# A change to a kernel

A Trainium2 kernel in Tile. Each change is traced through the code before it is run; then its result is given, and at the end why.

## The inputs

From the reference program:

~~~python
D_MODEL = 1024
BATCH = 1
SEQ = 1024
DEPTH = 1
DEC_BATCH = 8
DEC_SEQ = 16
PAST_LEN = 128
CHUNK = 64
LEFT_CHUNKS = 8
ATTN_REACH = LEFT_CHUNKS * CHUNK
N_HEADS_A = 8
HEAD_DIM_A = 64
D_A = N_HEADS_A * HEAD_DIM_A
REL_CLIP = 128
N_REL = 2 * REL_CLIP + 1
MLP_CHUNK = 128
N_GROUPS_B = 4
D_B = 512
GROUP_DIM_B = D_B // N_GROUPS_B
D_FF = ((8 * D_MODEL // 3 + 255) // 256) * 256
CONV_W = 3
N_BRANCH = 2
D_IN = 3 * D_A + 2 * D_B + N_BRANCH * D_MODEL
EPS = 1e-6
kernel_name = 'streaming_band_attn_spatial_gating_convffn'
_first_inputs = setup_inputs
_narrow_inputs = setup_inputs
~~~

The reference program's inputs, by name, type and shape:

~~~text
x_prompt: float32 [1, 1024, 1024]
x_sample: float32 [8, 16, 1024]
cache_attn_k: float32 [1, 8, 128, 8, 64]
cache_attn_v: float32 [1, 8, 128, 8, 64]
cache_ffn_conv: float32 [1, 8, 2, 2816]
c_prompt: float32 [1, 1024]
c_sample: float32 [8, 1024]
norm1_g: float32 [1, 1024]
norm2_g: float32 [1, 1024]
w_ada: float32 [1, 1024, 6144]
b_ada: float32 [1, 6144]
w_in: float32 [1, 1024, 4608]
q_norm_g: float32 [1, 64]
k_norm_g: float32 [1, 64]
rel_bias: float32 [1, 8, 257]
v_norm_g: float32 [1, 512]
w_spatial: float32 [1, 4, 128, 128]
b_spatial: float32 [1, 4, 128]
w_out_a: float32 [1, 512, 1024]
w_out_b: float32 [1, 512, 1024]
w_out: float32 [1, 1024, 1024]
w_ffn_in: float32 [1, 1024, 5632]
ffn_conv_w: float32 [1, 3, 2816]
ffn_conv_b: float32 [1, 2816]
w_ffn_out: float32 [1, 2816, 1024]
~~~

## The kernel

This version passes the check below. Parts that the changes do not touch are left out, as marked.

~~~python
from contextlib import ExitStack
from itertools import zip_longest
import concourse.bass as bass
import concourse.tile as tile
from concourse import mybir
from concourse._compat import with_exitstack
from concourse.masks import make_identity
F32 = mybir.dt.float32
F32R = mybir.dt.float32r
AF = mybir.ActivationFunctionType
ALU = mybir.AluOpType
AX = mybir.AxisListType
P = 128
D = 1024
KD = D // P
SEQ = 1024
NTP = SEQ // P
NT = NTP + 1
TOK = NT * P
CH = 384
NC = TOK // CH
QB = TOK // 4
DB, DS = 8, 16
H, DH = 8, 64
DA = H * DH
NPAIR = H // 2
NREL = 257
BAND = 640
DFF = 2816
NF = DFF // P
EPS = 1e-6
NEG = -1.0e30
@with_exitstack
def tile_layer(ctx: ExitStack, tc: tile.TileContext, io):
# ... lines 35 to 37 left out
    const = ctx.enter_context(tc.tile_pool(name="const", bufs=1))
    xp = ctx.enter_context(tc.tile_pool(name="xp", bufs=1))
    wp = ctx.enter_context(tc.tile_pool(name="wp", bufs=9))
    wst = ctx.enter_context(tc.tile_pool(name="wst", bufs=5))
    slot = ctx.enter_context(tc.tile_pool(name="slot", bufs=14))
    psums = ctx.enter_context(ExitStack())
    banks = {}
    def psum_phase(mm, tp, s):
        psums.close()
        pl = psums.enter_context(tc.tile_pool(name=f"psum{mm}{tp}{s}", bufs=1, space=bass.MemoryType.PSUM))
        banks.update(pool=pl, mm=mm, tp=tp, s=s)
    psum_phase(3, 3, 1)
    dram = ctx.enter_context(tc.tile_pool(name="dram", bufs=1, space=bass.MemoryType.DRAM))
    def dap(t, off, ap):
        return bass.AP(tensor=t.tensor, offset=t.offset + off, ap=ap)
    def stile(n, name, dt=F32):
        t = slot.tile([P, 1152], dt, tag="s", name=name)
        return t[:, :n]
    def mmps(name, n=512):
        return banks["pool"].tile([P, 512], F32, tag="mm", name=name, bufs=banks["mm"])[:, :n]
    def tpps(name, n=512):
        return banks["pool"].tile([P, 512], F32, tag="tp", name=name, bufs=banks["tp"])[:, :n]
    def sps2(name):
        return banks["pool"].tile([P, 2, 512], F32, tag="s", name=name, bufs=banks["s"])
    def split(hi, lo, src, eng=None):
        act.activation(hi, src, AF.Copy)
        (eng or dve).tensor_tensor(lo, src, hi.bitcast(F32), ALU.subtract)
    def load_w(src, shape, name, eng=None):
        n = 1
        for s in shape:
            n *= s
        st = wst.tile([P, 512], F32, tag="wst", name=f"{name}s")
        dst = st[:, :n]
        if len(shape) == 2:
            dst = dst.rearrange("p (a b) -> p a b", a=shape[0])
        if len(shape) == 3:
            dst = dst.rearrange("p (c a b) -> p c a b", c=shape[0], a=shape[1])
            for i in range(shape[0]):
                sp.dma_start(dst[:, i], src[:, i])
        else:
            sp.dma_start(dst, src)
        w = wp.tile([P, 2, 512], F32R, tag="w", name=name)
        split(w[:, 0, :n], w[:, 1, :n], st[:, :n], eng)
        return w
    def mm3(ps, pairs):
        n = len(pairs)
        for i, (ah, al, bh, bl) in enumerate(pairs):
            pe.matmul(ps, lhsT=ah, rhs=bh, start=(i == 0), stop=False)
            pe.matmul(ps, lhsT=ah, rhs=bl, start=False, stop=False)
            pe.matmul(ps, lhsT=al, rhs=bh, start=False, stop=(i == n - 1))
    def mm_tok(ps, xT, w, t, n):
        c, o = divmod(t * P, CH)
        hi, lo = xT[0][c], xT[1][c]
        mm3(ps, [(hi[:, k, o:o + P], lo[:, k, o:o + P], w[k][:, 0, :n], w[k][:, 1, :n]) for k in range(len(w))])
    def mm_feat(ps, xT, w, o, c):
        hi, lo = xT[0][c], xT[1][c]
        mm3(ps, [(w[k][:, 0, o:o + P], w[k][:, 1, o:o + P], hi[:, k, :], lo[:, k, :]) for k in range(len(w))])
    def new_xT(name):
        return [[xp.tile([P, KD, CH], F32R, tag=f"x{a}{c}", name=f"{name}{a}{c}") for c in range(NC)] for a in range(2)]
    ident = const.tile([P, P], F32, name="ident")
    make_identity(nc, ident)
    mhalf = const.tile([P, 4], F32, name="mhalf")
    pool.memset(mhalf, -0.5)
    def rstd_of(ss, n, width, pl, name):
        r = pl.tile([P, n], F32, tag=f"rs{n}", name=name, bufs=3)
        pool.tensor_scalar(r, ss, 1.0 / width, EPS, ALU.mult, ALU.add)
        pool.tensor_tensor(r, r, mhalf[:, 0:n], ALU.pow)
        return r
    NPAR = 2 * KD + KD + KD + 4 * NF + 1
    parT = const.tile([P, P], F32, name="parT")
    G2 = const.tile([P, KD, 9], F32, name="G2")
    S2 = const.tile([P, KD, 9], F32, name="S2")
    ada_d = dram.tile([3, P, 512], F32, name="ada_d")
    mb_d = dram.tile([KD, P, TOK], F32, name="mb_d")
    ga_d = dram.tile([KD, P, TOK], F32, name="ga_d")
    x1_d = dram.tile([TOK, D], F32, name="x1_d")
    aT_d = [dram.tile([P, TOK], F32, name=f"aT_d{f}") for f in range(NF)]
    rel_d = dram.tile([H, 512], F32, name="rel_d")
    relx_d = dram.tile([H, P, 512], F32, name="relx_d")
    x_p = io["x_prompt"].rearrange("b s d -> (b s) d")
    x_s = io["x_sample"].rearrange("b s d -> (b s) d")
    def xrows(t):
        return x_p[t * P:(t + 1) * P, :] if t < NTP else x_s
    w_in = io["w_in"][0]
    w_ada = io["w_ada"][0]
    cond = ctx_h.enter_context(tc.tile_pool(name="cond", bufs=1))
    cT = cond.tile([P, KD, 32], F32, name="cT")
    bp = ctx_h.enter_context(tc.tile_pool(name="bp", bufs=1))
    G1 = bp.tile([P, KD, 9], F32, name="G1")
    S1 = bp.tile([P, KD, 9], F32, name="S1")
    craw = stile(D, "craw")
    parr = cond.tile([P, P], F32, name="parr")
# ... lines 130 to 132 left out
    def load_x(c):
        buf = xp.tile([P, 3, D], F32, tag=f"x{c}2", name=f"xin{c}") if c < 2 else None
        for t in range(3 * c, 3 * c + 3):
            xts[t] = stile(D, f"x{t}") if buf is None else buf[:, t - 3 * c, :]
            sp.dma_start(xts[t], xrows(t))
            little()
            yield
    small = []
    def little():
        if small:
            sp.dma_start(*small.pop(0))
    def feat_rows(t):
        return t.rearrange("o (f p) -> (o f) p", p=P)
# ... lines 146 to 153 left out
    def load_ada(q):
        for u in (0, 2, 1, 3):
            dst = stile(D, f"adaw0_{q}_{u}").rearrange("p (k n) -> p k n", k=4)
            c0 = (u // 2) * D + q * 256
            r0 = (u % 2) * 512
            sp.dma_start(dst, w_ada[r0:r0 + 512, c0:c0 + 256].rearrange("(k r) n -> r k n", k=4))
            little()
            ada_u[q, u] = dst
            yield
    def both(*gens):
        for _ in zip_longest(*gens):
            pass
    both(load_ada(0), load_x(0))
    def load_block(src, n0, n, name, nk=KD, eng=None):
        return [load_w(src[k * P:(k + 1) * P, n0:n0 + n], [n], f"{name}_{k}", eng) for k in range(nk)]
    def load_pairs(src, n0, name, nk=KD):
        w = []
        for k in range(0, nk, 2):
            t = load_w(src[k * P:(k + 2) * P, n0:n0 + 256].rearrange("(k r) n -> r k n", k=2), [2, 256], f"{name}_{k}")
            w += [t[:, :, 0:256], t[:, :, 256:512]]
        return w
# ... lines 175 to 181 left out
    def normalise(xt, pl, jk, nm):
        ss = pl.tile([P, 1], F32, tag="ss", name=f"{nm}ss", bufs=4)
        act.activation(jk, xt, AF.Square, accum_out=ss)
        r = rstd_of(ss, 1, D, pl, f"{nm}r")
        dve.tensor_scalar(xt, xt, r, None, ALU.mult)
    def transpose_k(c, k, xs, nm):
        ps = tpps(f"{nm}ps{c}_{k}", CH)
        for i in range(3):
            pe.transpose(ps[:, i * P:(i + 1) * P], xs[i][:, k * P:(k + 1) * P], ident)
        return ps
    def modulate(xT, c, k, x, G, S, pl, nm, tag="modt", bufs=3):
        npr = CH if c < NC - 1 else CH - P
        t = pl.tile([P, CH], F32, tag=tag, name=f"{nm}t{c}_{k}", bufs=bufs)
# ... lines 195 to 221 left out
    def ada_T(sb, g):
        pst = tpps(f"adat{g}")
        for b in range(4):
            pe.transpose(pst[:, b * P:(b + 1) * P], sb[:, b * P:(b + 1) * P], ident)
        return pst.rearrange("p (b j r) -> p j b r", b=4, j=4)
    def bc9(v):
        return v.unsqueeze(2).to_broadcast([P, KD, 9])
    h1T = new_xT("h1T")
    wv = []
    NE = 5
    vbps = [mmps(f"vbps{t}") for t in range(3)]
    jps = sps2("jps").rearrange("p a b -> p (a b)")
    def mm_tok_k(ps, xT, w, t, k, n):
        c, o = divmod(t * P, CH)
        ah, al = xT[0][c][:, k, o:o + P], xT[1][c][:, k, o:o + P]
        pe.matmul(ps, lhsT=ah, rhs=w[:, 0, :n], start=(k == 0), stop=False)
        pe.matmul(ps, lhsT=ah, rhs=w[:, 1, :n], start=False, stop=False)
        pe.matmul(ps, lhsT=al, rhs=w[:, 0, :n], start=False, stop=(k == KD - 1))
    def vb_early(q, c):
        for k in (2 * q, 2 * q + 1):
            for t in range(3 * c, min(3 * c + 3, NE)):
                mm_tok_k(vbps[t], h1T, wv[k], t, k, 512)
    def load_wv(q):
        for k in (2 * q, 2 * q + 1):
            wv.append(load_w(w_in[k * P:(k + 1) * P, 2048:2560], [512], f"wv_{k}", pool))
    def ada_mm(q):
        ps = tpps(f"adaps0_{q}", P)
        for k in range(KD):
            for j in range(4):
                pe.matmul(ps[32 * j:32 * j + 32, :], lhsT=cT[:, k, :], rhs=ada_u[q, 2 * (j // 2) + k // 4][:, k % 4, (j % 2) * P:(j % 2 + 1) * P], start=(k == 0), stop=(k == KD - 1))
        return ps
    def shift_scale(q, ps):
        sb = bp.tile([P, P], F32, tag="adasb", name=f"adasb0_{q}", bufs=2)
        dve.tensor_copy(sb, ps)
        pst = tpps(f"adat0_{q}", P)
        pe.transpose(pst, sb, ident)
        pv = pst.rearrange("p (j r) -> p j r", j=4)
        qs = slice(2 * q, 2 * q + 2)
        def per_feature(v):
            return v[:, qs].unsqueeze(2).to_broadcast([P, 2, 9])
        dve.tensor_tensor(G1[:, qs, :], pv[:, 2:4, 0:9], per_feature(adab[:, KD:]), ALU.add)
        dve.tensor_tensor(G1[:, qs, :], G1[:, qs, :], per_feature(n1g), ALU.mult)
        dve.tensor_tensor(S1[:, qs, :], pv[:, 0:2, 0:9], per_feature(adab[:, 0:KD]), ALU.add)
    def modulate_q(c, q):
        for k in (2 * q, 2 * q + 1):
            modulate(h1T, c, k, xk[c][k], G1, S1, bp, "h1")
    xk = []
    ps0 = ada_mm(0)
# ... lines 270 to 272 left out
    adab = parT[:, 0:2 * KD]
    dve.tensor_scalar(adab[:, KD:], adab[:, KD:], 1.0, None, ALU.add)
    n1g = parT[:, 2 * KD:3 * KD]
    n2g = parT[:, 3 * KD:4 * KD]
    convw = parT[:, 4 * KD:4 * KD + 3 * NF].rearrange("p (j f) -> p j f", j=3)
    convb = parT[:, 4 * KD + 3 * NF:NPAR - 1]
    qgc = const.tile([P, 1], F32, name="qgc")
    dve.tensor_scalar(qgc, parT[:, NPAR - 1:NPAR], DH ** -0.5, None, ALU.mult)
    shift_scale(0, ps0)
    load_wv(0)
    both(load_ada(1))
    load_wv(1)
    both(load_x(1))
    xk.append(early_chunk(0))
    modulate_q(0, 0)
    vb_early(0, 0)
# ... lines 289 to 292 left out
    vb_early(1, 0)
    xk.append(early_chunk(1))
    both(load_ada(3))
    load_wv(3)
# ... lines 297 to 307 left out
    def ada_rest():
        for g in (1, 2):
# ... lines 310 to 321 left out
            sb = stile(512, f"adasb{g}")
            dve.tensor_tensor(sb, ps, bt, ALU.add)
            sp.dma_start(ada_d[g], sb)
            av = ada_T(sb, g)
            for j in range(2):
                if g == 1:
                    dve.tensor_copy(S2[:, 4 * j:4 * j + 4, :], av[:, 2 + j, :, 0:9])
                else:
                    dve.tensor_scalar(G2[:, 4 * j:4 * j + 4, :], av[:, j, :, 0:9], 1.0, None, ALU.add)
            if g == 2:
                dve.tensor_tensor(G2, G2, bc9(n2g), ALU.mult)
            yield
    ada_steps = ada_rest()
    if True:
        vg = bp.tile([P, 512], F32, name="vg")
        sp.dma_start(vg, dap(io["v_norm_g"], 0, [[0, P], [1, 512]]))
        bsp = bp.tile([P, 4, P], F32, name="bsp")
# ... lines 339 to 341 left out
        wsT = bp.tile([P, 4, P], F32, name="wsT")
# ... lines 343 to 345 left out
        dve.tensor_copy(wsT, ps.rearrange("p (g t) -> p g t", g=4))
        pool.affine_select(wsT, wsT, pattern=[[0, 4], [1, P]], compare_op=ALU.is_ge, fill=0.0, base=0, channel_multiplier=-1)
        wss = bp.tile([P, 4, P], F32, name="wss")
        pool.memset(wss, 0.0)
# ... lines 350 to 352 left out
        def mix_tile(t, vn):
            ws = wsT if t < NTP else wss
            mp = tpps(f"mixps{t}")
            for g in range(4):
                pe.matmul(mp[:, g * P:(g + 1) * P], lhsT=vn[:, g * P:(g + 1) * P], rhs=ws[:, g, :], start=True, stop=True)
            for g in range(4):
                md, ms, bs = mix[g][:, t * P:(t + 1) * P], mp[:, g * P:(g + 1) * P], bsp[:, g, :]
                if t == NTP:
                    md, ms = md.rearrange("p (b s) -> p b s", b=DB), ms.rearrange("p (b s) -> p b s", b=DB)
                    bs = bsp[:, g, 0:DS].unsqueeze(1).to_broadcast([P, DB, DS])
                dve.tensor_tensor(md, ms, bs, ALU.add)
        pmix = None
        both(load_x(2))
        junk = stile(D, "junk")
        for i in range(6, 9):
            normalise(xts[i], bp, junk, f"x{i}")
        for k in range(KD):
            ps = transpose_k(2, k, [xts[i] for i in range(6, 9)], "h1")
            modulate(h1T, 2, k, ps, G1, S1, bp, "h1")
        for t in range(NT):
            if t < NE:
                ps = vbps[t]
            else:
                ps = mmps(f"vbps{t}")
                mm_tok(ps, h1T, wv, t, 512)
            gv = bp.tile([P, 512], F32, tag="gv", name=f"gv{t}", bufs=2)
            act.activation(gv, ps, AF.Gelu_apprx_tanh)
            vn = bp.tile([P, 512], F32, tag="vn", name=f"vn{t}", bufs=2)
            ss = bp.tile([P, 1], F32, tag="ss", name=f"vss{t}", bufs=4)
# ... lines 382 to 391 left out
        for g in range(4):
# ... lines 393 to 395 left out
            for c in range(NC):
# ... lines 397 to 399 left out
                u = bp.tile([P, 512], F32, tag="gv", name=f"u{g}_{c}", bufs=2)[:, :CH]
                act.activation(u, ps, AF.Gelu_apprx_tanh)
                dve.tensor_tensor(u, u, mix[g][:, cs], ALU.mult)
                split(oh[:, cs], ol[:, cs], u)
            obT[0].append(oh)
            obT[1].append(ol)
        relt = stile(D, "relt")
        relr, rele = relt[0:H, 512:512 + NREL], relt[0:H, 0:512]
# ... lines 408 to 415 left out
        for blk in range(4):
            wg = load_pairs(w_in, 3584 + 256 * blk, f"wgb{blk}")
            sgs = []
            for i in range(2):
                sg = stile(TOK, f"sgb{blk}_{i}")
                for c in range(NC):
# ... lines 422 to 424 left out
                    if c != 1:
                        next(ada_steps, None)
                sgs.append(sg)
            wb = load_pairs(w_b, 256 * blk, f"wob{blk}", nk=4)
            for i in range(2):
# ... lines 430 to 439 left out
    with tc.tile_pool(name="atp", bufs=1) as atp:
        kg = atp.tile([P, DH], F32, name="kg")
# ... lines 442 to 447 left out
        def out_rows(new, cached, t, c0, n):
            if t < NTP:
                return io[new].rearrange("o b s h d -> (o b s) (h d)")[(t - 4) * P:(t - 3) * P, c0:c0 + n]
            return io[cached].rearrange("o b s h d -> (o b s) (h d)")[:, c0:c0 + n]
        def project_v(g):
            w = load_pairs(w_in, 2 * DA + 256 * g, f"wval{g}")
            if g:
                vs.extend(stile(SEQ, f"v{p}").rearrange("p (t n) -> p t n", t=NTP) for p in (2, 3))
            for t in range(NT):
                ps = mmps(f"vps{g}_{t}", 2 * P)
                mm_tok(ps, h1T, w, t, 2 * P)
                if t == NTP:
                    vd = sv[:, 256 * g:256 * (g + 1)]
                    act.activation(vd, ps, AF.Copy)
                    sp.dma_start(out_rows("o_vp", "o_vs", t, 256 * g, 256), vd)
                else:
                    for i in range(2):
                        vd = vs[2 * g + i][:, t, :]
# ... lines 466 to 469 left out
        def project_qk(p):
# ... lines 471 to 477 left out
            def finish(t, qk):
# ... lines 479 to 481 left out
                kt = tp[:, P:2 * P]
                made.add((p, t))
                if t == NTP:
                    act.activation(sqT[:, p, :], tp[:, 0:P], AF.Copy, scale=qgc)
# ... lines 486 to 495 left out
            for t in range(NT):
                ps = mmps(f"qkps{p}_{t}", 2 * P)
                mm_tok(ps, h1T, w, t, 2 * P)
                qk = atp.tile([P, 2 * P], F32, tag="qk", name=f"qk{p}_{t}", bufs=3)
                act.activation(qk, ps, AF.Square)
                ss = atp.tile([P, 4], F32, tag="ss4", name=f"ss{p}_{t}", bufs=3)
                dve.tensor_reduce(ss, qk.rearrange("p (a d) -> p a d", a=4), AX.X, ALU.add)
                r = rstd_of(ss, 4, DH, atp, f"qr{p}_{t}")
                dve.tensor_tensor(qk.rearrange("p (a d) -> p a d", a=4), ps.rearrange("p (a d) -> p a d", a=4), r.unsqueeze(2).to_broadcast([P, 4, DH]), ALU.mult)
                kv = qk[:, P:2 * P].rearrange("p (a d) -> p a d", a=2)
                pool.tensor_tensor(kv, kv, kg.unsqueeze(1).to_broadcast([P, 2, DH]), ALU.mult)
                if t >= 4:
                    sp.dma_start(out_rows("o_kp", "o_ks", t, p * P, P), qk[:, P:2 * P])
                pend.append((t, qk))
                if len(pend) > 2:
                    finish(*pend.pop(0))
# ... lines 512 to 515 left out
        def softmax_rows(s, ssum, m):
            dve.tensor_scalar(m, m, -1.0, None, ALU.mult)
            act.activation(s, s, AF.Exp, bias=m, accum_out=ssum)
            dve.reciprocal(ssum, ssum)
            dve.tensor_scalar(s, s, ssum, None, ALU.mult)
        def load_bias(p):
            bias = []
            for e in range(2):
                h = 2 * p + e
                b = atp.tile([P, BAND], F32, tag="bias", name=f"bias{h}", bufs=2)
                for i in range(2):
                    sp.dma_start(b[:, 192 * i:192 * (i + 1)], dap(rel_d, h * 512, [[0, P], [1, 192]]))
                sp.dma_start(b[:, 384:640], dap(relx_d, h * P * 512 + 254, [[511, P], [1, 256]]))
                pool.memset(b[0:64, 576:640], NEG)
                pool.memset(b[64:128, 0:64], NEG)
                bias.append(b)
            return bias
        def halves(e):
            return slice(64 * e, 64 * e + 64), slice(64 - 64 * e, 128 - 64 * e)
        qls = [atp.tile([P, 2, P], F32R, name=f"ql{i}") for i in range(2)]
        for ql in qls:
            pool.memset(ql.bitcast(F32), 0.0)
        def queries(p, t):
            qd = atp.tile([P, 2, P], F32R, tag="qd", name=f"qd{p}_{t}", bufs=2)
            ql = qls[t % 2]
            q = qf[:, t * P:(t + 1) * P]
            asked.add((p, t))
            act.activation(qd, q.unsqueeze(1).to_broadcast([P, 2, P]), AF.Copy)
            for e in range(2):
                hs, os_ = halves(e)
                pool.tensor_tensor(ql[hs, e, :], q[hs], qd[hs, e, :].bitcast(F32), ALU.subtract)
                dve.tensor_copy(qd[os_, e, :], q[hs])
            return qd, ql
        def attend(p, t, e, out):
            if (t, e) == (0, 0):
                out["bias"] = load_bias(p)
                out["q"] = {0: queries(p, 0)}
                oaT.append(stile(SEQ, f"oaT{p}"))
            assert (p, t) in made
            bias, kk, v = out["bias"], ks[p], vs[p]
            qd, ql = out["q"][t]
            L = min(BAND, (t + 1) * P)
            k0 = (t + 1) * P - L
            nk = L // P
            sps = sps2(f"s{p}_{t}_{e}")
            n2 = 1 if L <= 512 else 2
            lh = L // n2
            for i in range(n2):
                kc = slice(k0 + i * lh, k0 + (i + 1) * lh)
                pe.matmul(sps[:, i, :lh], lhsT=qd[:, e, :], rhs=kk[e][:, kc], start=True, stop=False)
                pe.matmul(sps[:, i, :lh], lhsT=ql[:, e, :], rhs=kk[e][:, kc], start=False, stop=True)
            if e == 0 and t + 1 < NTP:
                out["q"][t + 1] = queries(p, t + 1)
            s = atp.tile([P, BAND], F32, tag="sc", name=f"sc{p}_{t}_{e}", bufs=2)
            st = atp.tile([P, 4], F32, tag="st", name=f"st{p}_{t}_{e}", bufs=5)
            dve.tensor_tensor_reduce(out=s[:, :L].rearrange("p (i l) -> p i l", i=n2), in0=sps[:, 0:n2, :lh], in1=bias[e][:, BAND - L:].rearrange("p (i l) -> p i l", i=n2), scale=1.0, scalar=-3.0e38, op0=ALU.add, op1=ALU.max, accum_out=st[:, 0:1])
            softmax_rows(s[:, :L], st[:, 1:2], st[:, 0:1])
            yield
            pT = atp.tile([P, BAND], F32, tag="pT", name=f"pT{p}_{t}_{e}", bufs=3)
            for b0 in range(0, nk, 4):
                nb = min(4, nk - b0)
                tp = tpps(f"ptp{p}_{t}_{e}_{b0}")
                for i in range(nb):
# ... lines 579 to 590 left out
        def sample_setup():
            qs = stile(DB * NPAIR * 32 + P, "qbd")
            bc, bn = qs[:, DB * NPAIR * 32:], atp.tile([P, DS], F32, name="bn")
# ... lines 594 to 603 left out
        def sample(b):
            if not setup:
                setup.extend(sample_setup())
            qbd, bc, bn = setup
# ... lines 608 to 617 left out
            for a in range(NPAIR):
                rs = slice(32 * a, 32 * a + 32)
                pe.matmul(sps[rs, 0, 0:P], lhsT=qbd[:, b, a, :], rhs=ckT[:, a * P:(a + 1) * P], start=True, stop=True)
                pe.matmul(sps[rs, 1, 0:P], lhsT=qbd[:, b, a, :], rhs=skT[:, a, :], start=True, stop=True)
            s = atp.tile([P, BAND], F32, tag="sc", name=f"ssc{b}", bufs=2)
            st = atp.tile([P, 4], F32, tag="st", name=f"sst{b}", bufs=5)
            dve.tensor_tensor_reduce(out=s[:, 0:P], in0=sps[:, 0, 0:P], in1=bc, scale=1.0, scalar=-3.0e38, op0=ALU.add, op1=ALU.max, accum_out=st[:, 0:1])
            pool.memset(s[:, P:2 * P], NEG)
            dve.tensor_tensor_reduce(out=s[:, P + DS * b:P + DS * (b + 1)], in0=sps[:, 1, DS * b:DS * (b + 1)], in1=bn, scale=1.0, scalar=-3.0e38, op0=ALU.add, op1=ALU.max, accum_out=st[:, 2:3])
            dve.tensor_tensor(st[:, 0:1], st[:, 0:1], st[:, 2:3], ALU.max)
            softmax_rows(s[:, :2 * P], st[:, 1:2], st[:, 0:1])
# ... lines 629 to 632 left out
            pT = atp.tile([P, BAND], F32, tag="pT", name=f"spT{b}", bufs=3)
# ... lines 634 to 636 left out
            for a in range(NPAIR):
                rs = slice(32 * a, 32 * a + 32)
                pe.matmul(o[rs, 0:P], lhsT=pT[:, 32 * a:32 * a + 32], rhs=ckv[:, DA + a * P:DA + (a + 1) * P], start=True, stop=False)
                pe.matmul(o[rs, 0:P], lhsT=pT[:, P + 32 * a:P + 32 * a + 32], rhs=sv[:, a * P:(a + 1) * P], start=False, stop=True)
            ob = atp.tile([P, P], F32, tag="qk", name=f"sob{b}", bufs=3)
            dve.tensor_copy(ob, o[:, 0:P])
# ... lines 643 to 649 left out
        def gate_a(blk):
            wg = load_pairs(w_in, 2560 + 256 * blk, f"wga{blk}")
            for i in range(2):
                for c in range(NC):
                    ps = mmps(f"gaps{blk}_{i}_{c}", CH)
                    mm_feat(ps, h1T, wg, i * P, c)
                    g = wst.tile([P, 512], F32, tag="wst", name=f"ga{blk}_{i}_{c}")[:, :CH]
                    act.activation(g, ps, AF.Copy)
                    sp.dma_start(ga_d[2 * blk + i, :, c * CH:(c + 1) * CH], g)
                    yield
# ... lines 660 to 665 left out
        qks = [project_qk(p) for p in range(NPAIR)]
        for _ in range(NT):
            next(qks[0])
        gates = (x for blk in range(4) for x in gate_a(blk))
        v23 = project_v(1)
        def rest(p):
            return [(qks[p], 0.3)] * 2
        def qk(p, n=NT):
            return [(qks[p], 2.7)] * n
        def gate(n):
            return [(gates, 3.9)] * n
        v = [(v23, 2.6)] * NT
        fills = [qk(1, 2) + rest(0) + qk(1, NT - 2),
                 v[:2] + rest(1) + v[2:] + qk(2),
                 qk(3, 2) + rest(2) + qk(3, NT - 2),
                 gate(2) + rest(3) + gate(22)]
        live = []
        def step():
            for g in list(live):
                if next(g, live) is live:
                    live.remove(g)
        for p in range(NPAIR):
            out = {}
            units = [(attend(p, t, e, out), 0.4 + min(t + 1, 5) / 5) for t in range(NTP) for e in range(2)]
            if p == NPAIR - 1:
                su = [(sample(b), 0.8) for b in range(DB)]
                units = units[:4] + [u for i in range(DB) for u in (units[4 + i], su[i])] + units[4 + DB:]
            fill = fills[p]
            share = sum(f[1] for f in fill) / sum(u[1] for u in units)
            owed = 0.0
            for u, w in units:
                step()
                next(u)
                live.append(u)
                owed += w * share
                while fill and owed >= 0.5 * fill[0][1]:
                    f, w = fill.pop(0)
                    next(f)
                    owed -= w
            for f, w in fill:
                next(f)
        while live:
            step()
    def gate_rows(g, j, gp, gs):
        base = (g * P + 32 * j) * 512
        sp.dma_start(gp, dap(ada_d, base, [[0, P], [1, 512]]))
        for b in range(DB):
            sp.dma_start(gs[DS * b:DS * (b + 1), :], dap(ada_d, base + (1 + b) * 512, [[0, DS], [1, 512]]))
    psum_phase(6, 2, 0)
    oah = [[], []]
    for p in range(NPAIR):
        hi, lo = stile(TOK, f"oah{p}", F32R), stile(TOK, f"oal{p}", F32R)
        for c in range(NC):
            cs = slice(c * CH, (c + 1) * CH)
            if c < NC - 1:
                split(hi[:, cs], lo[:, cs], oaT[p][:, cs])
            else:
                split(hi[:, c * CH:SEQ], lo[:, c * CH:SEQ], oaT[p][:, c * CH:SEQ])
                split(hi[:, SEQ:], lo[:, SEQ:], oaS[:, p, :])
        oah[0].append(hi)
        oah[1].append(lo)
    mT = new_xT("mT")
    w_a = io["w_out_a"][0]
    with tc.tile_pool(name="mp", bufs=1) as mp_:
        for j in range(KD):
# ... lines 731 to 737 left out
            for c in range(NC):
# ... lines 739 to 741 left out
                m = mp_.tile([P, CH], F32, tag="m", name=f"m{j}_{c}", bufs=3)
                dve.tensor_tensor(m, ps, sga[:, cs], ALU.mult)
                pool.tensor_tensor(m, m, mb[:, cs], ALU.add)
                split(mT[0][c][:, j, :], mT[1][c][:, j, :], m)
    NV = 306
    def staged(name, n=512):
        return wst.tile([P, 512], F32, tag="wst", name=name)[:, :n]
    class Operands:
        def __init__(self, u):
            self.u, self.g, self.r = u, {}, {}
        def raws(self, names):
            for n in names:
                self.r[n] = stile(4 * QB, f"raw{n}{self.u}").rearrange("p (k n) -> p k n", k=4)
        def slots(self, names):
            for n in names:
                self.g[n] = [stile(4 * QB, f"op{n}{self.u}", F32R).rearrange("p (k n) -> p k n", k=4)]
        def chunks(self, c, names):
            ts = [xp.tile([P, 10, QB], F32R, tag=f"x{a}{c}", name=f"op{self.u}{a}{c}") for a in range(2)]
            for i, n in enumerate(names[:4]):
                self.g[n] = [ts[i // 2][:, 4 * (i % 2):4 * (i % 2) + 4, :]]
            self.g[names[4]] = [t[:, 8:10, :] for t in ts]
        def at(self, op, k):
            r = []
            for part in "hl":
                g = self.g[op + part]
                r.append(g[0][:, k, :] if len(g) == 1 else g[k // 2][:, k % 2, :])
            return r
        def sum(self, dst, x, y, op, a=0, b=QB):
            dve.tensor_tensor(*(self.r[n][:, :, a:b] for n in (dst, x, y)), op)
        def split(self, op, src):
            h, l, r = self.g[op + "h"], self.g[op + "l"], [self.r[src]]
            n = max(len(h), len(l))
            for i in range(n):
                hh, ll, rr = (g[i] if len(g) == n else g[0][:, 2 * i:2 * i + 2, :] for g in (h, l, r))
                act.activation(hh, rr, AF.Copy)
                dve.tensor_tensor(ll, rr, hh.bitcast(F32), ALU.subtract)
        def modulated(self, name, k, x, o, on_act=True):
            t = self.r[name][:, k % 4, o:o + x.shape[-1]]
            if on_act:
                act.activation(t, x, AF.Identity, bias=S2[:, k, 0:1], scale=G2[:, k, 0:1])
            else:
                dve.tensor_scalar(t, x, G2[:, k, 0:1], S2[:, k, 0:1], ALU.mult, ALU.add)
        def modulated_samples(self, name, h, x, o):
            t = self.r[name][:, :, o:o + P].rearrange("p k (b s) -> p k b s", b=DB)
            ks = slice(4 * h, 4 * h + 4)
            for v, src, op in ((G2, x.rearrange("p (k b s) -> p k b s", k=4, b=DB), ALU.mult), (S2, t, ALU.add)):
                dve.tensor_tensor(t, src, v[:, ks, 1:9].unsqueeze(3).to_broadcast([P, 4, DB, DS]), op)
    def x1_T(ts, k, nm):
        ps = tpps(f"h2ps{nm}_{k}", P * len(ts))
        for i, t in enumerate(ts):
            pe.transpose(ps[:, i * P:(i + 1) * P], x1[t][:, k * P:(k + 1) * P], ident)
        return ps
    opnd = [Operands(0), Operands(1)]
    RAWS = ["11", "12", "21", "22"]
    SUMS = {"S1": ("S1", "21", "22", ALU.add), "S3": ("21", "11", "21", ALU.subtract), "S2": ("11", "S1", "11", ALU.subtract), "S4": ("12", "12", "11", ALU.subtract)}
    HOME = {"A11": "11", "A12": "12", "A22": "22", "S1": "S1", "S3": "21", "S2": "11", "S4": "12"}
    def sums(o, names, a=0, b=QB):
        for n in names:
            o.sum(*SUMS[n], a, b)
    def low_slot(o, n):
        o.slots([n + "l"])
        o.split(n, HOME[n])
    def transposed(tag, t, h):
        ps = tpps(f"h2ps{tag}_{h}")
        for i in range(4):
            pe.transpose(ps[:, i * P:(i + 1) * P], x1[t][:, (4 * h + i) * P:(4 * h + i + 1) * P], ident)
        return ps
    def between():
        o = opnd[0]
        yield 2, 0.0
        o.raws(RAWS[:2])
        for k in range(KD):
            o.modulated(RAWS[k // 4], k, x1_T((0, 1, 2), k, "0")[:, 0:QB], 0)
            yield 2, 0.65
        o.raws(RAWS[2:])
        o.chunks(0, ("A11h", "A11l", "A12h", "A12l", "A22h"))
        o.split("A11", "11")
        yield 2, 1.4
        o.split("A12", "12")
        yield 4, 1.4
        for k in range(KD):
            o.modulated(RAWS[2 + k // 4], k, x1_T((2, 3, 4), k, "1")[:, 32:32 + QB], 0)
            yield 4, 0.65
        o.raws(["S1"])
        for n in ("S1", "S3", "S2", "S4"):
            sums(o, (n,))
            yield 4, 1.4
        yield 5, 0.0
        o.chunks(1, ("A22l", "S1h", "S3h", "S2h", "S4h"))
        o.split("A22", "22")
        yield 5, 1.4
        for n in ("S2", "S1", "S3", "S4"):
            low_slot(o, n)
            yield 6, 1.4
        o = opnd[1]
        o.raws(RAWS)
        for k in range(KD):
            ps = x1_T((4, 5, 6), k, "2")
            o.modulated(RAWS[k // 4], k, ps[:, 64:64 + QB], 0)
            o.modulated(RAWS[2 + k // 4], k, ps[:, 64 + QB:], 0)
            yield 6, 0.95
        for n in ("A11", "A12"):
            o.slots((n + "h", n + "l"))
            o.split(n, HOME[n])
            yield 8, 1.4
        o.raws(["S1"])
        for h in range(2):
            o.modulated_samples(RAWS[2 + h], h, transposed("S", NTP, h), QB - P)
            yield 8, 1.4
        sums(o, ("S1", "S3"), QB - P, QB)
        yield 8, 1.4
        sums(o, ("S2", "S4"), QB - P, QB)
        yield 8, 1.4
    def last_tile():
        o = opnd[1]
        for h in range(2):
            ps = transposed("L", last, h)
            for i in range(4):
                o.modulated(RAWS[2 + h], 4 * h + i, ps[:, i * P:(i + 1) * P], 32, i % 2 == 0)
        yield
        sums(o, ("S1", "S3", "S2", "S4"), 0, QB - P)
        o.chunks(2, ("A22h", "A22l", "S1h", "S3h", "S2h"))
        low_slot(o, "S2")
        yield
        low_slot(o, "S1")
        yield
        low_slot(o, "S3")
        yield
        o.split("A22", "22")
        yield
        o.slots(["S4h"])
        low_slot(o, "S4")
        yield
    g1pool = ExitStack()
    ow = g1pool.enter_context(tc.tile_pool(name="ow", bufs=1))
    g1p, g1s, junk2 = (ow.tile([P, D], F32, name=n) for n in ("g1p", "g1s", "junk2"))
    for j in range(2):
        gate_rows(1, j, g1p[:, 512 * j:512 * (j + 1)], g1s[:, 512 * j:512 * (j + 1)])
    x1 = [stile(D, f"x1_{t}") for t in range(NT)]
    w_o = io["w_out"][0]
    wfi = io["w_ffn_in"][0].rearrange("(h k p) (a n) -> h p k a n", h=2, p=P, a=2)
    def up_weights(f, W):
        raw = {}
        for h in range(2):
            for a in range(2):
                t = staged(f"b{f}_{h}{a}")
                sp.dma_start(t.rearrange("p (k n) -> p k n", k=4), wfi[h, :, :, a, f * P:(f + 1) * P])
                raw[h, a] = t
        b11, b12, b21, b22 = raw[0, 0], raw[0, 1], raw[1, 0], raw[1, 1]
        def put(name, src):
            w = wp.tile([P, 2, 512], F32R, tag="w", name=f"w{name}_{f}")
            split(w[:, 0, :], w[:, 1, :], src)
            W[name] = w
        put("B11", b11)
        yield
        put("B21", b21)
        t3 = staged(f"t3_{f}")
        pool.tensor_tensor(t3, b22, b12, ALU.subtract)
        pool.tensor_tensor(b12, b12, b11, ALU.subtract)
        t1 = b12
        yield
        t2 = staged(f"t2_{f}")
        pool.tensor_tensor(t2, b22, t1, ALU.subtract)
        put("T2", t2)
        yield
        put("T1", t1)
        pool.tensor_tensor(b21, b21, t2, ALU.subtract)
        yield
        put("T3", t3)
        yield
        put("T4", b21)
        yield
        put("B22", b22)
        yield
    W = [{} for _ in range(NF)]
    ws = [up_weights(f, W[f]) for f in range(NF)]
    last = NTP - 1
    by_hand = ctx.enter_context(ExitStack())
    by_hand.enter_context(tc.manual_schedule(engines={pe.engine, act.engine, dve.engine}))
    passes = [(0, range(5)), (1, range(NT)), (0, (5, 6, 8, 7))]
    def wo_tiles(blk, i, wo):
        for k in range(KD):
            wo.append(load_w(w_o[k * P:(k + 1) * P, 512 * blk:512 * (blk + 1)], [512], f"wo{i}_{k}"))
            yield
    halves_of = {}
    scaled_at = {}
    later = []
    step_n, credit, need = 0, 0.0, None
    fill = between()
    need, cost = next(fill)
    def scale_tile(t, ss):
        r = rstd_of(ss, 1, D, ow, f"x1n{t}r")
        later.append((step_n + 3, lambda: dve.tensor_scalar(x1[t], x1[t], r, None, ALU.mult)))
        scaled_at[t] = step_n + 6
    def square_tile(t):
        ss = ow.tile([P, 1], F32, tag="ss", name=f"x1n{t}ss", bufs=4)
        act.activation(junk2, x1[t], AF.Square, accum_out=ss)
        later.append((step_n + 1, lambda: scale_tile(t, ss)))
    def do_later():
        for e in [e for e in later if e[0] <= step_n]:
            later.remove(e)
            e[1]()
    wos = [[] for _ in passes]
    loads = [wo_tiles(blk, i, wos[i]) for i, (blk, _) in enumerate(passes)] + [ws[0]]
    for _ in loads[0]:
        pass
    for i, (blk, tiles) in enumerate(passes):
        for t in tiles:
            bs = slice(512 * blk, 512 * (blk + 1))
            xr = ow.tile([P, 512], F32, tag="xr", name=f"xr{blk}_{t}", bufs=4)
            sp.dma_start(xr, xrows(t)[:, bs])
            ps = mmps(f"mxps{blk}_{t}")
            c, o = divmod(t * P, CH)
            hi, lo = mT[0][c], mT[1][c]
            for k in range(KD):
                w = wos[i][k]
                for n, (a, b) in enumerate(((hi, 0), (hi, 1), (lo, 0))):
                    pe.matmul(ps, lhsT=a[:, k, o:o + P], rhs=w[:, b, :], start=(k == n == 0), stop=(k == KD - 1 and n == 2))
                step_n += 1
                credit = min(credit + 0.68, 0.7)
                if t == tiles[-1]:
                    next(loads[i + 1], None)
                    credit -= 0.68
                do_later()
                while credit > 0 and need is not None and scaled_at.get(need, 1 << 20) <= step_n:
                    need, cost = next(fill, (None, 0))
                    credit -= cost
            gt = g1p if t < NTP else g1s
            dve.tensor_tensor(x1[t][:, bs], ps, gt[:, bs], ALU.mult)
            (pool if i < 2 else dve).tensor_tensor(x1[t][:, bs], x1[t][:, bs], xr, ALU.add)
            credit -= 0.7
            if t in halves_of:
                sp.dma_start(x1_d[t * P:(t + 1) * P, :], x1[t])
                later.append((step_n + (2 if i < 2 else 1), lambda t=t: square_tile(t)))
            halves_of[t] = True
    for _ in fill:
        pass
    while later:
        step_n += 1
        do_later()
    for _ in ws[0]:
        pass
    g1pool.close()
    fp = ctx.enter_context(tc.tile_pool(name="fp", bufs=1))
    glast = fp.tile([P, 512], F32, name="glast")
    ccT = fp.tile([P, 3, P], F32, name="ccT")
    def vtile(name, n=QB):
        return fp.tile([P, NV], F32, tag="v", name=name, bufs=16)[:, :n]
    wfo = io["w_ffn_out"][0]
    ccr = staged("ccr").rearrange("p (a b) -> p a b", b=P)
    pool.memset(ccr[:, 2, :], 0.0)
    ccsrc = io["cache_ffn_conv"].rearrange("o b j (f p) -> (o b j f) p", p=P)
    for i in range(3):
        n = min(P, 2 * DB * NF - i * P)
        sp.dma_start(ccr[0:n, i, :], ccsrc[i * P:i * P + n, :])
    ps = tpps("ccps")
    for i in range(3):
        pe.transpose(ps[:, i * P:(i + 1) * P], ccr[:, i, :], ident)
    dve.tensor_copy(ccT, ps[:, 0:3 * P].rearrange("p (a b) -> p a b", a=3))
    ccv = ccT.rearrange("p a b -> p (a b)")[:, 0:2 * DB * NF].rearrange("p (b j f) -> p f b j", b=DB, j=2)
    pool.memset(glast[:, 18 * NF:], 0.0)
    glv = glast[:, 0:18 * NF].rearrange("p (r f) -> p f r", f=NF)
    def product(ps, u, op, w, begin):
        n = 0
        for k in range(4):
            hi, lo = opnd[u].at(op, k)
            ks = slice(k * P, (k + 1) * P)
            for wj, x in ((0, hi), (0, lo), (1, hi)):
                pe.matmul(ps, lhsT=w[:, wj, ks], rhs=x, start=(begin and n == 0), stop=(n == 11), skip_group_check=True)
                n += 1
    halo = [None]
    def gate_rows_in(f, c, fill):
        gp = vtile(f"gp{f}_{c}", NV)
        if c == 0:
            pool.memset(gp[:, 0:2], 0.0)
        else:
            pool.tensor_copy(gp[:, 0:2], halo[0][:, QB:QB + 2])
        halo[0] = gp
        npr = min(QB, SEQ - c * QB)
        fill(gp[:, 2:2 + npr], 0, npr)
        sg = None
        if npr < QB:
            sg = gp[:, npr + 2:npr + 2 + DB * 18].rearrange("p (b s) -> p b s", b=DB)
            fill(sg[:, :, 2:18], npr, QB)
            dve.tensor_copy(sg[:, :, 0:2], ccv[:, f, :, :])
            dve.tensor_copy(glv[:, f, 0:2], gp[:, npr:npr + 2])
            dve.tensor_copy(glv[:, f, 2:18].rearrange("p (b j) -> p b j", b=DB), sg[:, :, 16:18])
        return gp, sg, npr
    def conv(f, c, gp, sg, npr):
        w0, w1, w2, bb = convw[:, 0, f:f + 1], convw[:, 1, f:f + 1], convw[:, 2, f:f + 1], convb[:, f:f + 1]
        gc = vtile(f"gc{f}_{c}")
        parts = [(gp[:, 0:npr], gp[:, 1:npr + 1], gp[:, 2:npr + 2], gc[:, :npr])]
        if sg is not None:
            parts.append((sg[:, :, 0:16], sg[:, :, 1:17], sg[:, :, 2:18], gc[:, npr:].rearrange("p (b s) -> p b s", b=DB)))
        for a0, a1, a2, g in parts:
            act.activation(g, a0, AF.Identity, bias=bb, scale=w0)
            dve.scalar_tensor_tensor(g, a1, w1, g, ALU.mult, ALU.add)
            dve.scalar_tensor_tensor(g, a2, w2, g, ALU.mult, ALU.add)
        act.activation(gc, gc, AF.Gelu_apprx_tanh)
        return gc
    def gated(f, c, gc, up):
        dve.tensor_tensor(gc, gc, up, ALU.mult)
        sp.dma_start(aT_d[f][:, c * QB:(c + 1) * QB], gc)
    def unit(f, u, W):
        ca, cb = 2 * u, 2 * u + 1
        X, Y, Z = (mmps(f"{n}{f}_{u}", QB) for n in "XYZ")
        product(X, u, "A11", W["B11"], True)
        x1c = vtile(f"x1c{f}_{u}")
        act.activation(x1c, X, AF.Copy)
        yield
        product(Y, u, "A12", W["B21"], True)
        def sum_in(dst, a, b):
            y, x = Y[:, a:b], x1c[:, a:b]
            if len(dst.shape) == 3:
                y, x = (v.rearrange("p (b s) -> p b s", b=DB) for v in (y, x))
            dve.tensor_tensor(dst, y, x, ALU.add)
        gca = conv(f, ca, *gate_rows_in(f, ca, sum_in))
        yield
        product(X, u, "S2", W["T2"], False)
        u2 = vtile(f"u2{f}_{u}")
        act.activation(u2, X, AF.Copy)
        yield
        product(Z, u, "S1", W["T1"], True)
        yield
        product(X, u, "S3", W["T3"], False)
        u3 = vtile(f"u3{f}_{u}")
        act.activation(u3, X, AF.Copy)
        upb = vtile(f"upb{f}_{u}")
        dve.tensor_tensor(upb, Z, u3, ALU.add)
        yield
        product(X, u, "A22", W["T4"], False)
        def copy_in(dst, a, b):
            src = X[:, a:b]
            if len(dst.shape) == 3:
                src = src.rearrange("p (b s) -> p b s", b=DB)
            act.activation(dst, src, AF.Copy)
        gcb = conv(f, cb, *gate_rows_in(f, cb, copy_in))
        gated(f, cb, gcb, upb)
        yield
        product(Z, u, "S4", W["B22"], False)
        dve.tensor_tensor(u2, Z, u2, ALU.add)
        gated(f, ca, gca, u2)
        yield
    def conv_rows():
# ... lines 1086 to 1095 left out
        for i in range(1, 4):
            n = min(P, 18 * NF - i * P)
            sp.dma_start(cs_[i * P - n0:i * P - n0 + n, :], glo[0:n, i, :])
    def down_steps():
        for g in range(3):
            ts = range(3 * g, 3 * g + 3)
            acc, ops = {}, {}
            def weights(f):
                a = load_w(aT_d[f][:, g * CH:(g + 1) * CH], [CH], f"a{g}_{f}")
                w = [load_w(wfo[f * P:(f + 1) * P, hf * 512:(hf + 1) * 512], [512], f"wfo{g}_{f}_{hf}") for hf in range(2)]
                ops[f] = a, w
            def step(f, t, hf):
                a, w = ops[f]
                o = slice((t - 3 * g) * P, (t - 3 * g + 1) * P)
                if f == 0:
                    acc[t, hf] = mmps(f"fops{t}_{hf}")
                for i, (x, y) in enumerate(((0, 0), (0, 1), (1, 0))):
                    pe.matmul(acc[t, hf], lhsT=a[:, x, o], rhs=w[hf][:, y, :], start=(f == 0 and i == 0), stop=(f == NF - 1 and i == 2))
            weights(0)
            for f in range(NF - 2):
                if f:
                    weights(f)
                for t in ts:
                    for hf in range(2):
                        step(f, t, hf)
                        if g == 0 and f == 0:
                            yield
                if g == 0 and f == 0:
                    conv_rows()
                    g2p, g2s = stile(D, "g2p"), stile(D, "g2s")
# ... lines 1126 to 1129 left out
            for t in ts:
                xr = stile(D, f"x1r{t}")
                sp.dma_start(xr, x1_d[t * P:(t + 1) * P, :])
                y = stile(D, f"y{t}")
                gt = g2p if t < NTP else g2s
                dst = io["o_yp"].rearrange("b s d -> (b s) d")[t * P:(t + 1) * P, :] if t < NTP else io["o_ys"].rearrange("b s d -> (b s) d")
                for hf in range(2):
                    for f in (NF - 2, NF - 1):
                        step(f, t, hf)
                    hs = slice(512 * hf, 512 * (hf + 1))
                    dve.tensor_tensor(y[:, hs], acc[t, hf], gt[:, hs], ALU.mult)
                    dve.tensor_tensor(y[:, hs], y[:, hs], xr[:, hs], ALU.add)
                    sp.dma_start(dst[:, hs], y[:, hs])
    prev = None
    late = last_tile()
    for f in range(NF):
        nxt = ws[f + 1] if f + 1 < NF else iter(())
        for u in range(2):
            g = unit(f, u, W[f])
            for i in range(5):
                next(g)
                if prev is not None and i < 2:
                    next(prev)
                if f == 0 and (u, i) >= (0, 1):
                    next(late, None)
                if u == 1 or i >= 3:
                    next(nxt, None)
                if (f, u) == (NF - 1, 1) and i >= 2:
                    next(down)
            prev = g
        if f == 0:
# ... lines 1161 to 1163 left out
    for _ in range(2):
        next(prev)
        next(down)
    for _ in down:
        pass
_INS = ["x_prompt", "x_sample", "cache_attn_k", "cache_attn_v", "cache_ffn_conv", "c_prompt", "c_sample",
        "norm1_g", "norm2_g", "w_ada", "b_ada", "w_in", "q_norm_g", "k_norm_g", "rel_bias", "v_norm_g",
        "w_spatial", "b_spatial", "w_out_a", "w_out_b", "w_out", "w_ffn_in", "ffn_conv_w", "ffn_conv_b", "w_ffn_out"]
_OUTS = [("o_yp", (1, 1024, 1024)), ("o_ys", (8, 16, 1024)), ("o_kp", (1, 1, 512, 8, 64)), ("o_vp", (1, 1, 512, 8, 64)),
         ("o_cp", (1, 1, 2, 2816)), ("o_ks", (1, 8, 16, 8, 64)), ("o_vs", (1, 8, 16, 8, 64)),
         ("o_spv", (1, 8, 16, 4, 128)), ("o_cs", (1, 8, 2, 2816))]
def kernel(**inputs):
    import numpy as _np
    import concourse.bacc as _bacc
    from concourse.bass_utils import run_bass_kernel_spmd as _run
    nc = _bacc.Bacc("TRN2", target_bir_lowering=False, num_devices=1)
    arrays, io = {}, {}
    for name in _INS:
        a = _np.ascontiguousarray(inputs[name])
        arrays[f"in_{name}_dram"] = a
        io[name] = nc.dram_tensor(f"in_{name}_dram", a.shape, mybir.dt.from_np(a.dtype), kind="ExternalInput").ap()
    for name, shape in _OUTS:
        io[name] = nc.dram_tensor(f"{name}_dram", shape, F32, kind="ExternalOutput").ap()
    with tile.TileContext(nc, schedule_with_timeline_sim=True) as tc:
        tile_layer(tc, io)
    r = _run(nc, [arrays], core_ids=[0])
    return tuple(r.results[0][f"{name}_dram"] for name, _ in _OUTS)
~~~

## The check

Each version is built for the chip and then run in the instruction-level simulator with its race detector on. The run must end, and the outputs must be finite and agree with the reference within bounds. A version can fail by a data race, a semaphore race, a deadlock, NaN or inf, wrong values, a read of memory that it has not written, or a refusal by the build. The simulator fills memory that was never written with NaN and refuses most reads of bytes that still belong to an earlier tile. Tile gives a tile its slot at its first write; tiles of one tag take their slots in the order in which the code first writes them, while other ready work may be reordered; a deadlock over slots is found when the kernel is built.

## Change 1, to the kernel above

~~~diff
--- before.py
+++ after.py
@@ -808,50 +808,54 @@
         return ps
     def between():
         o = opnd[0]
-        yield 2, 0.0
+        yield 2, True, 0.65, 0.0
         o.raws(RAWS[:2])
         for k in range(KD):
             o.modulated(RAWS[k // 4], k, x1_T((0, 1, 2), k, "0")[:, 0:QB], 0)
-            yield 2, 0.65
+            yield 2, True, 0.65, 0.0
         o.raws(RAWS[2:])
         o.chunks(0, ("A11h", "A11l", "A12h", "A12l", "A22h"))
         o.split("A11", "11")
-        yield 2, 1.4
+        yield 2, True, 1.3, 1.4
         o.split("A12", "12")
-        yield 4, 1.4
+        yield 4, True, 0.65, 0.0
         for k in range(KD):
             o.modulated(RAWS[2 + k // 4], k, x1_T((2, 3, 4), k, "1")[:, 32:32 + QB], 0)
-            yield 4, 0.65
+            yield 4, True, 0.65, 0.0
         o.raws(["S1"])
         for n in ("S1", "S3", "S2", "S4"):
             sums(o, (n,))
-            yield 4, 1.4
-        yield 5, 0.0
-        o.chunks(1, ("A22l", "S1h", "S3h", "S2h", "S4h"))
-        o.split("A22", "22")
-        yield 5, 1.4
-        for n in ("S2", "S1", "S3", "S4"):
-            low_slot(o, n)
-            yield 6, 1.4
+            yield 4, True, 0.0, 1.4
+        for n in ("S2", "S1"):
+            o.slots((n + "h", n + "l"))
+            o.split(n, HOME[n])
+            yield 4, True, 1.3, 1.4
+        yield 5, False, 1.3, 1.4
+        o.chunks(1, ("S3h", "S3l", "A22l", "S4h", "S4l"))
+        for n in ("S3", "A22", "S4"):
+            o.split(n, HOME[n])
+            yield 5, False, 1.3, 1.4
         o = opnd[1]
         o.raws(RAWS)
+        yield 6, True, 0.95, 0.0
         for k in range(KD):
             ps = x1_T((4, 5, 6), k, "2")
             o.modulated(RAWS[k // 4], k, ps[:, 64:64 + QB], 0)
             o.modulated(RAWS[2 + k // 4], k, ps[:, 64 + QB:], 0)
-            yield 6, 0.95
+            yield 6, True, 0.95, 0.0
         for n in ("A11", "A12"):
             o.slots((n + "h", n + "l"))
             o.split(n, HOME[n])
-            yield 8, 1.4
+            yield 6, True, 1.3, 1.4
         o.raws(["S1"])
+        yield 8, True, 0.0, 1.4
         for h in range(2):
             o.modulated_samples(RAWS[2 + h], h, transposed("S", NTP, h), QB - P)
-            yield 8, 1.4
+            yield 8, True, 0.0, 1.4
         sums(o, ("S1", "S3"), QB - P, QB)
-        yield 8, 1.4
+        yield 8, True, 0.0, 1.4
         sums(o, ("S2", "S4"), QB - P, QB)
-        yield 8, 1.4
+        yield 8, True, 0.0, 1.4
     def last_tile():
         o = opnd[1]
         for h in range(2):
@@ -923,16 +927,27 @@
         for k in range(KD):
             wo.append(load_w(w_o[k * P:(k + 1) * P, 512 * blk:512 * (blk + 1)], [512], f"wo{i}_{k}"))
             yield
-    halves_of = {}
     scaled_at = {}
     later = []
-    step_n, credit, need = 0, 0.0, None
+    step_n, halves_done = 0, [0] * NT
+    credit = {"act": 0.0, "dve": 0.0}
     fill = between()
-    need, cost = next(fill)
+    item = next(fill)
+    def spend(a, d):
+        credit["act"] -= a
+        credit["dve"] -= d
+    def fill_in(e):
+        while e is not None and min(credit.values()) > 0:
+            t, scaled, a, d = e
+            if not ((scaled_at.get(t, 1 << 20) <= step_n) if scaled else halves_done[t] == 2):
+                break
+            spend(a, d)
+            e = next(fill, None)
+        return e
     def scale_tile(t, ss):
         r = rstd_of(ss, 1, D, ow, f"x1n{t}r")
         later.append((step_n + 3, lambda: dve.tensor_scalar(x1[t], x1[t], r, None, ALU.mult)))
-        scaled_at[t] = step_n + 6
+        scaled_at[t] = step_n + 5
     def square_tile(t):
         ss = ow.tile([P, 1], F32, tag="ss", name=f"x1n{t}ss", bufs=4)
         act.activation(junk2, x1[t], AF.Square, accum_out=ss)
@@ -958,22 +973,21 @@
                 for n, (a, b) in enumerate(((hi, 0), (hi, 1), (lo, 0))):
                     pe.matmul(ps, lhsT=a[:, k, o:o + P], rhs=w[:, b, :], start=(k == n == 0), stop=(k == KD - 1 and n == 2))
                 step_n += 1
-                credit = min(credit + 0.68, 0.7)
-                if t == tiles[-1]:
-                    next(loads[i + 1], None)
-                    credit -= 0.68
+                for e in credit:
+                    credit[e] = min(credit[e] + 0.72, 2.0)
+                if t == tiles[-1] and next(loads[i + 1], loads) is not loads:
+                    spend(0.63, 0.69)
                 do_later()
-                while credit > 0 and need is not None and scaled_at.get(need, 1 << 20) <= step_n:
-                    need, cost = next(fill, (None, 0))
-                    credit -= cost
+                item = fill_in(item)
             gt = g1p if t < NTP else g1s
             dve.tensor_tensor(x1[t][:, bs], ps, gt[:, bs], ALU.mult)
             (pool if i < 2 else dve).tensor_tensor(x1[t][:, bs], x1[t][:, bs], xr, ALU.add)
-            credit -= 0.7
-            if t in halves_of:
+            spend(0.0, 0.7 if i < 2 else 1.4)
+            halves_done[t] += 1
+            if halves_done[t] == 2:
+                spend(1.25, 0.75)
                 sp.dma_start(x1_d[t * P:(t + 1) * P, :], x1[t])
-                later.append((step_n + (2 if i < 2 else 1), lambda t=t: square_tile(t)))
-            halves_of[t] = True
+                later.append((step_n + 2, lambda t=t: square_tile(t)))
     for _ in fill:
         pass
     while later:
~~~

### Trace

1. Hunks in order.
 - `between()`: yields become `(tile, scaled, act cost, dve cost)`. S2 and S1 of `opnd[0]` get high and low parts in tag "s" slots, under gate 4. `chunks(1, ...)` now holds S3h, S3l, A22l, S4h, S4l, under gate `5, False`. The A11/A12 splits of `opnd[1]` move from gate 8 to gate 6.
 - Setup: `halves_of` becomes `halves_done`; `credit` becomes a dict; `spend` and `fill_in` are new; `scaled_at[t]` becomes `step_n + 5`.
 - Pass loop: new credit arithmetic, `next(loads[i + 1], loads) is not loads`, and `square_tile` always at +2.

2. Generator protocol. `item = next(fill)` gives `(2, True, 0.65, 0.0)`. `fill_in` unpacks four fields, and every changed yield has four. On exhaustion `next(fill, None)` gives None and the `e is not None` test stops the loop. Each tuple gates the block after its own yield. `step_n`, `fill` and `scaled_at` are read from the enclosing scope at call time. `next(loads[i + 1], loads)` returns None for a live generator, so the loading itself is unchanged: 8 steps of the last tile advance `wo_tiles` through its 8 yields, with index at most 3 of the four entries in `loads`.

3. Can a transpose be emitted before its tile is scaled? Let a tile finish at step S. Square is emitted at S+2, `scale_tile` at S+3, the dve scale at S+6, and `scaled_at` = S+8. `do_later()` runs before `fill_in`, so even in the same step the scale would come first.
 - x1_T((0,1,2)): gate 2. Tiles 0 and 1 finish earlier in pass 1.
 - x1_T((2,3,4)): the yield after `o.split("A12", "12")` is `4, True`.
 - x1_T((4,5,6)): after the last `yield 5, False` comes `o.raws(RAWS)`, then `yield 6, True`, and only then k = 0.
 - transposed("S", 8): `yield 8, True` stands before `for h in range(2)`.
 The dependency tracker therefore sees write before read in all four.

4. What if the fill lags until `for _ in fill: pass`, which runs before the `while later` flush? Pass 2 order is 5, 6, 8, 7. Tile 8 finishes at S and tile 7 supplies S+1..S+8, so its scale at S+6 is already emitted. Only tile 7 remains in `later`, and `between` never reads `x1[7]`. `last_tile` reads it after the flush. The former +1 in pass 2 is not needed for this order.

5. Does chunk 1 overwrite live mT? Tags x01 and x11 have one buffer each and hold mT chunk 1, used by tiles 3, 4 and 5 (5*128 = 640, 640 // 384 = 1). Their last reader is tile 5 of pass 2. `halves_done[5]` becomes 1 in pass 1 and 2 only after the 24 matmuls of tile 5 in pass 2 are emitted. The first write, `o.split("S3", "21")`, stands behind `yield 5, False`. Tiles 6, 8 and 7 read chunk 2. On the manually ordered engines the release depends only on earlier instructions, so there is neither overlap nor a cycle.

6. Operand layout. `ts[0]` holds S3h at 0:4, S3l at 4:8; `ts[1]` holds A22l at 0:4, S4h at 4:8; S4l is the pair of `[:, 8:10, :]` halves. A22h stays such a pair in chunk 0.
 - `split("A22")`: h has 2 parts and l has 1, n = 2, with l and raw cut `2*i:2*i+2`.
 - `split("S4")`: h 1, l 2, the same with roles swapped.
 - S3, S2, S1: one part each.
 `at` indexes `[k // 2][:, k % 2, :]` for pairs and `[:, k, :]` otherwise. The names used by products, A11, A12, S2, S1, S3, A22 and S4, all have h and l. The matmul operands remain F32R tiles in SBUF, width 288.

7. Are the raws right when split? Sums run S1 = 21+22, S3 = 11-21 into 21, S2 = 11-S1 into 11, S4 = 12-11 into 12. A11 and A12 are split before them. S2 and S1 are split after all four sums, while 21, 22 and 12 remain untouched until S3, A22 and S4 are split. `opnd[1]` has its own raw tiles.

8. Tag "s" has 14 slots; this is the place for a slot deadlock. Live tiles in emission order, counting all of x1_5..8 as present even when not yet written:
 - raws 11, 12 with nine x1: 11.
 - x1_0 and x1_1 end; raws 21, 22: 7 + 4 = 11.
 - x1_2 and x1_3 end; S1: 5 + 5 = 10.
 - S2h, S2l: 12, then 11 ends: 11. S1h, S1l: 13, then S1 ends: 12.
 - S3, A22, S4 split: 21, 22, 12 end: 9 (x1_4..8 plus four operand slots).
 - `opnd[1]` four raws: 13. After x1_T((4,5,6)) three x1 end: 10.
 - A11h, A11l: 12. A12h, A12l: 14, exactly full.
 - S1 of `opnd[1]` would be the fifteenth. Is it written too early? `o.raws(["S1"])` only names it; its first write is `sums(o, ("S1", "S3"), ...)`, after both `modulated_samples`, whose transposes were the last reads of x1_8. Live is then 13, and S1 makes 14.

9. `last_tile` continues: x1_7 ends after its transposes, leaving 13. S2l makes 14 and frees 11; S1l makes 14 and frees S1; S3l frees 21; splitting A22 frees 22; S4h and S4l then fit. `opnd[0]` holds four slots for the whole up projection, formerly four low parts and now two highs and two lows, so this tail is unchanged in count.

10. Does early A11/A12 splitting starve a later x1 first write? x1_5..8 are first written in pass 1, while gate 6 opens in pass 2 at the earliest. The early S2/S1 splits may precede x1 first writes in pass 1, but step 8 already reserves those, and its maximum there is 13.

11. Other resources. tp has 2 banks; each transpose group is followed at once by its readers, before another group is requested. Tag "w" allocations keep their places: load k comes after the matmuls of step k. ow tags "ss" (4) and "rs1" (3) see one tile per 8 steps with use ended within 6. No new engine touches PSUM, and PSUM reads by act and dve stay Tile-ordered. The Trainium skill's PSUM page wants different engines' accesses to one bank kept apart; each tile here is its own bank.

12. Weighing. No fault was found; credit values shift only when fills are emitted, and the gates hold for every value. The riskiest new access is the split of S3 into the former mT chunk 1, closed by `yield 5, False` with `halves_done[t] == 2`; next is slot use, which peaks at exactly 14. The unseen lines of `unit` and `down_steps` are not needed for this. The forecast is a pass.

Verdict before the run: it passes the check (chance of passing: 94 in 100).

### Result

The version passed the check.

## Why change 1 passed

A near version deadlocked:

~~~text
DeadlockException: Deadlock detected!
Tile wo2_5s_9119 (needed by I-9120, InstDMACopy from kernel.py::78) is waiting for a slot of tag 'wst' of pool 'wst' (bufs=5); all of that tag's slots are held by wo2_0s_9079, wo2_1s_9087, wo2_2s_9095, wo2_3s_9103, wo2_4s_9111.
Tile op001_9067 (needed by I-9069, InstActivation from kernel.py::776) is waiting for a slot of tag 'x01' of pool 'xp' (bufs=1); all of that tag's slots are held by mT01_7918.
Tile xr0_8_9220 (needed by I-9221, InstDMACopy from kernel.py::968) is waiting for a slot of tag 'xr' of pool 'ow' (bufs=4); all of that tag's slots are held by xr0_5_9142, xr0_6_9184, xr1_7_9032, xr1_8_9073.
[cut]
~~~

From that version to this one:

~~~diff
--- before.py
+++ after.py
@@ -930,5 +930,5 @@
     scaled_at = {}
     later = []
-    step_n, done_tiles = 0, set()
+    step_n, halves_done = 0, [0] * NT
     credit = {"act": 0.0, "dve": 0.0}
     fill = between()
@@ -937,13 +937,12 @@
         credit["act"] -= a
         credit["dve"] -= d
-    def fill_in():
-        global_item = item
-        while global_item is not None and min(credit.values()) > 0:
-            t, scaled, a, d = global_item
-            if not ((scaled_at.get(t, 1 << 20) <= step_n) if scaled else t in done_tiles):
+    def fill_in(e):
+        while e is not None and min(credit.values()) > 0:
+            t, scaled, a, d = e
+            if not ((scaled_at.get(t, 1 << 20) <= step_n) if scaled else halves_done[t] == 2):
                 break
             spend(a, d)
-            global_item = next(fill, None)
-        return global_item
+            e = next(fill, None)
+        return e
     def scale_tile(t, ss):
         r = rstd_of(ss, 1, D, ow, f"x1n{t}r")
@@ -980,14 +979,14 @@
                     spend(0.63, 0.69)
                 do_later()
-                item = fill_in()
+                item = fill_in(item)
             gt = g1p if t < NTP else g1s
             dve.tensor_tensor(x1[t][:, bs], ps, gt[:, bs], ALU.mult)
             (pool if i < 2 else dve).tensor_tensor(x1[t][:, bs], x1[t][:, bs], xr, ALU.add)
             spend(0.0, 0.7 if i < 2 else 1.4)
-            if t in done_tiles:
+            halves_done[t] += 1
+            if halves_done[t] == 2:
                 spend(1.25, 0.75)
                 sp.dma_start(x1_d[t * P:(t + 1) * P, :], x1[t])
                 later.append((step_n + 2, lambda t=t: square_tile(t)))
-            done_tiles.add(t)
     for _ in fill:
         pass
~~~

The easiest break was the first write to `chunks(1, ...)`. Those tiles use tags x01 and x11, `bufs=1`, and replace mT chunk 1. Its last readers are tile 5's matmuls in the final pass `(0, (5, 6, 8, 7))`. The fill item waits on `yield 5, False`, and `halves_done[t] == 2` holds only after both column halves of tile 5 have been emitted.

In the near version, `done_tiles.add(t)` ran after any half, so `t in done_tiles` was already true for tile 5 during pass 1. The message matches. Activation I-9069 needs op001, tag x01, held by mT01_7918, and its id is below wo2_0s_9079. On the manually ordered scalar engine the wo2 splits likely sit behind it. All five `wst` slots are then held by wo2_0s to wo2_4s and wo2_5s waits. Tile 5's matmuls need the wo2 weights, and they would release mT01. The xr wait is likely a consequence.

The rule comes from the code (`bufs=1`, manual order) and the message. Passing `item` as an argument instead of through `global_item` changes nothing here.

The build found this deadlock, so nothing reaches a chip.

The trace in hindsight. The forecast was right; step 5 decided it, finding tile 5's second half as the release of mT chunk 1. Step 8's slot count recounts to a peak of 14.
Step 1 is false: "The A11/A12 splits of `opnd[1]` move from gate 8 to gate 6". A11 already followed `yield 6, 0.95`; only A12 moved.
Step 7 is false: "S2 = 11-S1 into 11". `("11", "S1", "11", ALU.subtract)` gives S1 minus 11. Step 12 is false where it speaks of "The unseen lines of `unit`": `unit` is printed whole, and only `down_steps` has lines left out. None of these affects the outcome.
The pass settles the tag "s" doubt of steps 8 to 10, for this build. No step names the cycle through `wst` and the weight splits, though step 5's order excludes it. No step rested on left-out lines.

To carry over. When fill work on manually ordered engines first writes a one-buffer tag that replaces an operand, check that its gate opens only after the operand's last reader is emitted, counting every pass that visits the tile.
